# A change to a kernel

A Trainium2 kernel in raw Bass. Each change is traced through the code before it is run; then its result is given, and at the end why.

## The inputs

From the reference program:

~~~python
D_MODEL = 1024
BATCH = 1
SEQ = 512
DEPTH = 1
N_MIXERS = 2
N_ATTN_LAYERS = (DEPTH + N_MIXERS - 1) // N_MIXERS
N_FOURIER_LAYERS = DEPTH // N_MIXERS
N_DIFF_HEADS = 8
DIFF_HEAD_DIM = D_MODEL // N_DIFF_HEADS // 2
DIFF_V_DIM = 2 * DIFF_HEAD_DIM
Q_BLOCK = 128
N_FOURIER_GROUPS = 4
FOURIER_GROUP_DIM = D_MODEL // N_FOURIER_GROUPS
N_EXPERT_GROUPS = 4
EXPERTS_PER_GROUP = 4
N_EXPERTS = N_EXPERT_GROUPS * EXPERTS_PER_GROUP
EXPERT_TOP_K = 2
D_EXPERT = D_MODEL // 2
N_ADA = 6
ADA_INIT_SCALE = 0.5
EPS = 1e-6
DEPTH_2 = 2
N_ATTN_HEADS = 8
HEAD_DIM = D_MODEL // 16
ATTN_DIM = N_ATTN_HEADS * HEAD_DIM
FORGET_BIAS_MEAN = 3.0
POOL_WINDOWS = (2, 4, 8, 16)
N_POOL_GROUPS = len(POOL_WINDOWS)
POOL_GROUP_DIM = D_MODEL // 8
POOL_DIM = N_POOL_GROUPS * POOL_GROUP_DIM
EVEN_IN_DIM = 3 * ATTN_DIM + N_ATTN_HEADS + POOL_DIM
EVEN_MIX_DIM = ATTN_DIM + POOL_DIM
CONV_DIM = D_MODEL
CONV_WIDTH = 31
D_FF = 2816
FFN_CONV_WIDTH = 3
N_EVEN = (DEPTH_2 + 1) // 2
def setup_inputs(seed=0):
    out = dict(first_inputs(seed))
    for name, value in second_inputs(seed + 1).items():
        if name != "x":
            out[name + "_2"] = value
    return out
def setup_inputs(seed=0):
    import zlib
    import numpy as np
    out = dict(_drawn_inputs(seed))
    spreads = {}
    factors = {'norm_mix': 5.969,
     'norm_ffn': 4.306,
     'attn_lam_q1': 200.0,
     'attn_lam_k1': 53.16,
     'attn_lam_q2': 8.0,
     'attn_lam_k2': 8.0,
     'attn_subln': 6.316,
     'router_group_b': 8.0,
     'router_expert_b': 8.0,
     'even_q_norm_g_2': 6.118,
     'even_k_norm_g_2': 4.964,
     'odd_dw_b_2': 3.254,
     'odd_ln_b_2': 6.627,
     'ffn_conv_b_2': 3.172}
    for name, (base, spread) in spreads.items():
        noise = np.random.default_rng([zlib.crc32(name.encode()), seed]).standard_normal(out[name].shape)
        drawn = base * np.exp(spread * noise) if base else spread * noise
        out[name] = __import__('jax').numpy.asarray(drawn.astype(out[name].dtype))
    for name, factor in factors.items():
        out[name] = (out[name] * factor).astype(out[name].dtype)
    return out
~~~

## The kernel

This version passes the check below. Parts that the changes do not touch are left out, as marked.

~~~python
from contextlib import ExitStack
import concourse.bass as bass
from concourse import mybir
F32 = mybir.dt.float32
F32R = mybir.dt.float32r
I32 = mybir.dt.int32
U32 = mybir.dt.uint32
ALU = mybir.AluOpType
ACT = mybir.ActivationFunctionType
AX = mybir.AxisListType
P = 128
T = 512
NT = T // P
D = 1024
KC = D // P
H = 8
DH = 64
NE = 16
NG = 4
# ... lines 20 to 22 left out
FC = FF // P
WIN = (2, 4, 8, 16)
TAPS = 31
# ... lines 26 to 30 left out
LAST_FIRST = [KC - 1, KC - 2] + list(range(KC - 2))
A_GROUPS = 32 // SLOTS
STREAM_B = 180
POOL_TAPS = 10
# ... lines 35 to 38 left out
class Cols:
    def __init__(self, widths):
        self.at, self.n = {}, 0
        for name, w in widths:
            self.at[name] = (self.n, w)
            self.n += w
    def __getitem__(self, name):
        a, w = self.at[name]
# ... lines 47 to 53 stand in the diff
              ("ln_g", KC), ("ln_b", KC), ("dw_w", KC * TAPS), ("ffn_norm", 2 * KC),
              ("ffn_w", 2 * FC * 2 * 3), ("ffn_b", 2 * FC * 2)])
class Stream:
    def __init__(self, sem, name, src, raw, hi, lo, continues=None, groups=0):
        self.src, self.raw, self.hi, self.lo, self.groups = src, raw, hi, lo, groups
        if continues is not None:
# ... lines 60 to 66 left out
    def load(self, sp, i, c, src_i=None):
        s = c % SLOTS
        j = i if src_i is None else src_i
        i = i + self.groups
        src = self.src[j:j + 1, s] if isinstance(j, int) else self.src[bass.ds(j, 1), s]
        sp.wait_ge(self.lo_done, i * SLOTS + (c + 1))
        sp.dma_start(self.raw[:, s, :], src).then_inc(self.loaded[s], 16)
# ... lines 74 to 85 left out
    def ready(self, pe, i, c):
# ... lines 87 to 92 left out
def build(nc, a, out):
    ctx = ExitStack()
    with ctx:
        def sb(name, shape, dt=F32, stack=ctx):
            return stack.enter_context(nc.sbuf_tensor(name, shape, dt))
        def sem(name):
            return ctx.enter_context(nc.semaphore(name))
        const = sb("const", [P, CONST.n])
# ... lines 101 to 106 left out
        w_lo = sb("w_lo", [P, SLOTS, 1024], F32R)
        tmp = sb("tmp", [P, 4, T])
        ones = sb("ones", [P, P])
        mod = sb("mod", [P, 6 * KC])
# ... lines 111 to 120 stand in the diff
        iota_r = sb("iota_r", [P, P])
        src_e = sb("src_e", [P, 1], U32)
        dst_e = sb("dst_e", [P, 1], U32)
        pool_carrier = sb("pool_carrier", [P, 4])
# ... lines 125 to 128 left out
        at_r = sb("at_r", [P, 2, 2])
        at_c = sb("at_c", [P, 2, 1])
        lam_prod = sb("lam_prod", [P, 2])
        lam_exp = sb("lam_exp", [P, 2])
        neg_lam = sb("neg_lam", [P, 2])
        subln = sb("subln", [P, 1])
        o_ssq = sb("o_ssq", [P, NT, H])
        o_std = sb("o_std", [P, NT, H])
        o_r = sb("o_r", [P, NT, H])
        with ExitStack() as st:
            ada = sb("ada", [P, 4, 2, 2048], stack=st)
            ada_acc = sb("ada_acc", [P, 2048], stack=st)
        with ExitStack() as st:
            qk = sb("qk", [P, 2 * H, T], stack=st)
            v = sb("v", [P, NT, D], stack=st)
            with ExitStack() as st2:
                adb = sb("adb", [P, 2, 2 * D], stack=st2)
                adb_acc = sb("adb_acc", [P, 2, 2 * D], stack=st2)
# ... lines 147 to 149 left out
            o = sb("o", [P, NT, D], stack=st)
# ... lines 151 to 188 left out
        with ExitStack() as st:
            with ExitStack() as st2:
                h32 = sb("h32", [P, KC, T], stack=st2)
# ... lines 192 to 197 stand in the diff
            e_hid = sb("e_hid", [P, FE], stack=st)
            hid_hi = sb("hid_hi", [P, FEC, P], F32R, stack=st)
            hid_lo = sb("hid_lo", [P, FEC, P], F32R, stack=st)
            e_y = sb("e_y", [P, D], stack=st)
# ... lines 202 to 212 left out
        h_dram = nc.dram_tensor("h_dram", (T, D), F32, kind="Internal").ap()
        y_dram = nc.dram_tensor("y_dram", (2 * T, D), F32, kind="Internal").ap()
        ps = ctx.enter_context(nc.psum_tensor("ps", [P, 8, T], F32))
        SSQ, RB = 7, 6
        def C(name, i=0, w=None):
            s = CONST[name]
            return const[:, s] if w is None else const[:, s.start + i:s.start + i + w]
        def PR(name, i=0, w=None):
            s = PARAM[name]
            return param[:, s] if w is None else param[:, s.start + i:s.start + i + w]
        def PR_at(name, i, per=1, off=0):
            s = PARAM[name]
            at = i * per + (s.start + off)
            return param[:, at:at + 1] if isinstance(i, int) else param[:, bass.ds(at, 1)]
# ... lines 227 to 229 left out
        def sems(names):
            return [sem(n) for n in names.split()]
        in_const, in_x = sems("in_const in_x")
        in_ada = [sem(f"in_ada{q}") for q in range(4)]
        in_adb = [sem(f"in_adb{s}") for s in range(2)]
        ones_done, cond_done = sems("ones_done cond_done")
# ... lines 236 to 242 stand in the diff
        hd_ready, s_ready, s_free, nm_ready, exp_ready = sems("hd_ready s_ready s_free nm_ready exp_ready")
        r_ready, c_ready, a1_ready, a_ready = sems("r_ready c_ready a1_ready a_ready")
        tr_ready, pt_ready, o_ready, o_copied, o_squared = sems("tr_ready pt_ready o_ready o_copied o_squared")
        o_std_done, o_r_done, o_scaled, o_tr = sems("o_std_done o_r_done o_scaled o_tr")
        h32_done, h_turned, h_tok_done, h_stored, logits_done = sems("h32_done h_turned h_tok_done h_stored logits_done")
        route, route_sel, route_exp, route_pos, rounds_done = sems("route route_sel route_exp route_pos rounds_done")
        onehot_done, slots_done, slot_idx, iota_done, idx_ready = sems("onehot_done slots_done slot_idx iota_done idx_ready")
        gathered, e_turned, e_hi_done, e_lo_done = sems("gathered e_turned e_hi_done e_lo_done")
        silu_done, hid_done, hid_turned, hid_hi_done, hid_lo_done = sems(
            "silu_done hid_done hid_turned hid_hi_done hid_lo_done")
        y_evicted, scattered, y_free, y_added, y_turned = sems("y_evicted scattered y_free y_added y_turned")
        y_loaded = in_ada
        out_sem = sem("out_sem")
        w2_in, q2_done, q2_sq, q2_ssq, q2_std, q2_r, q2_rrep, q2_rb, k2_done = sems(
            "w2_in q2_done q2_sq q2_ssq q2_std q2_r q2_rrep q2_rb k2_done")
        v2_done, u2_zero, u2_done, wf_hi_done, wf_done = sems("v2_done u2_zero u2_done wf_hi_done wf_done")
        f_rows, f_copied = sems("f_rows f_copied")
        f_mm, f_step, f_exp, f_cum, f_turned, c_rows_done = sems("f_mm f_step f_exp f_cum f_turned c_rows_done")
        win_step, win_done, mix_step, mixed_done, pool_mm = sems("win_step win_done mix_step mixed_done pool_mm")
        g_hd, g_ck, g_nck, g_s, g_free, g_nm, g_exp, g_r, g_p = sems(
            "g_hd g_ck g_nck g_s g_free g_nm g_exp g_r g_p")
        g_tr, g_pt, g_o, g_hi, g_lo = sems("g_tr g_pt g_o g_hi g_lo")
        tap0, tap1, conv_done, silu2, gv_done, ghi_done, glo_done, down_done = sems(
            "tap0 tap1 conv_done silu2 gv_done ghi_done glo_done down_done")
        diag_done, pe_taps, merge_step = sems("diag_done pe_taps merge_step")
        glu_zero, part_zero, sig_done, glu_done, dve_tap, prod_done, part_step, part_done, centred, ln_silu = sems(
# ... lines 269 to 271 left out
        def _(sp):
# ... lines 273 to 300 left out
            for n, m in enumerate(LAST_FIRST):
                sp.wait_ge(x_new, 6 * KC + n + 1)
                sp.dma_start(out[:, m], x[:, m]).then_inc(out_sem, 16)
            sp.wait_ge(out_sem, 16 * KC)
        @block.scalar
        def _(act):
            norm = [0]
# ... lines 308 to 315 stand in the diff
            def split_and_square(stream, i, c0, blocks, n, ready):
                for c in range(KC + 1):
                    if c < blocks:
                        stream.split_hi(act, i, c0 + c + AHEAD)
                    if c:
# ... lines 321 to 328 stand in the diff
                    if bias is None:
                        ins = act.activation(h_hi[:, k], tmp[:, k % 4], ACT.Copy)
                    else:
                        ins = act.activation(h_hi[:, k], tmp[:, k % 4], ACT.Identity, bias=bias(k))
                    ins.then_inc(hhi_done, 1)
            act.wait_ge(in_const, 48)
            act.activation(cond[:], PR("c"), ACT.Silu).then_inc(cond_done, 1)
            act.wait_ge(in_x, 16)
            rms_squares(0)
            rms_std(0)
# ... lines 339 to 341 left out
            hi_parts(0, bias=lambda k: mod[:, k:k + 1])
            with act.Fori(0, 2 * H // SLOTS) as i:
                for c in range(SLOTS):
                    sa.split_hi(act, i, c + AHEAD)
                    sa.multiplied(act, i, c)
                    act.activation(qk[:, bass.ds(i * SLOTS + c, 1)], ps[:, c % 2:c % 2 + 1], ACT.Copy,
                                   scale=const[:, bass.ds(i * SLOTS + (c + CONST["qkscale"].start), 1)])\
# ... lines 349 to 356 left out
            act.activation(lam_exp[:], ps[:, RB, 0:2], ACT.Exp).then_inc(lam_e, 1)
            def exps(i, t):
                for half in range(2):
                    act.wait_ge(nm_ready, i * 8 + (t + 1))
                    act.activation(at_p[:, t % 2 * 2 + half], at_p[:, t % 2 * 2 + half], ACT.Exp,
                                   bias=at_nm[:, t % 2, half:half + 1],
                                   accum_out=at_sum[:, t % 2, half:half + 1]).then_inc(exp_ready, 1)
# ... lines 364 to 389 left out
            act.activation(o_std[:], o_ssq[:], ACT.Sqrt, bias=C("eps"), scale=1.0 / P).then_inc(o_std_done, 1)
            for k in range(KC):
                act.wait_ge(o_tr, k + 1)
                act.activation(h_hi[:, k], ps[:, k % 4], ACT.Copy, scale=subln[:, 0:1]).then_inc(hhi_done, 1)
# ... lines 394 to 436 left out
            with act.Fori(0, n_rounds) as r:
# ... lines 438 to 448 left out
                expert_act(r, NE - 1)
                i = r * EXPERT_GROUPS + (EXPERT_GROUPS - 1)
                hidden_hi(r * NE + (NE - 1))
# ... lines 452 to 461 stand in the diff
            for c in range(AHEAD):
                sb_.split_hi(act, 0, c)
            hi_parts(2 * KC)
            with act.Fori(0, 2) as i:
                for c in range(SLOTS):
# ... lines 467 to 470 left out
                    act.activation(qk_sq[:, bass.ds(i * SLOTS + c, 1)], k2[:, bass.ds(i * SLOTS + c, 1)], ACT.Square)\
# ... lines 472 to 478 left out
            act.activation(qk_std[:].rearrange("p k t j -> p (k t j)"), ps[:, SSQ, 0:KC * NT * 2], ACT.Sqrt,
                           bias=C("eps")).then_inc(q2_std, 1)
# ... lines 481 to 483 left out
            for c in range(SLOTS):
# ... lines 485 to 487 left out
                if c == 0:
                    act.wait_ge(f_step, 2)
                    act.activation(fl[:, 2], fl[:, 1], ACT.Exp, scale=-1.0).then_inc(f_exp, 1)
# ... lines 491 to 509 left out
            def g_out_hi(i, t):
                j, q = t // NT, t % NT
                rows, cols = slice(j * DH, (j + 1) * DH), slice(q * P, (q + 1) * P)
                act.wait_ge(g_o, i * 8 + (2 + t + 1))
                dst = h_hi[rows, i:i + 1, cols] if isinstance(i, int) else h_hi[rows, bass.ds(i, 1), cols]
                act.activation(dst, ps[rows, 6 + t % 2:7 + t % 2, 0:P], ACT.Copy).then_inc(g_hi, 1)
# ... lines 516 to 535 left out
            for c in range(NG):
                act.wait_ge(pool_mm, c + 1)
                act.activation(h_hi[:, NG + c], ps[:, 2 + c % 2], ACT.Copy, scale=PR("pool_scale", c, 1)).then_inc(hhi_done, 1)
            split_and_square(sb_, 4, 0, KC, 4, 3 * KC)
            def ffn_act(f, n, t_at, i0, c0):
                rms_std(n)
                hi_parts(t_at)
                with act.Fori(0, 2 * FC // SLOTS) as it:
                    for c in range(SLOTS):
# ... lines 545 to 548 left out
                        act.activation(tmp[:, c], ps[:, c], ACT.Identity,
                                       scale=PR_at("ffn_w", it, 6, 3 * p + (f * 2 + val) * 3 * FC + 2),
                                       bias=PR_at("ffn_b", it, 2, p + (f * 2 + val) * FC)).then_inc(tap0, 1)
                        if val:
                            act.wait_ge(conv_done, it * 4 + (f * 2 * FC + 4 + c))
                            act.activation(tmp[:, c - 1], tmp[:, c - 1], ACT.Silu).then_inc(silu2, 1)
                            act.wait_ge(gv_done, it * 2 + (f * FC + p + 1))
                            act.activation(gv_hi[:, bass.ds(it * 2 + p, 1)], tmp[:, c:c + 1], ACT.Copy).then_inc(ghi_done, 1)
# ... lines 557 to 567 left out
            with act.Fori(0, KC // 2) as it:
                for c in range(SLOTS):
                    sb_.split_hi(act, it + 22, 2 + c + AHEAD)
                    if c % 2:
# ... lines 572 to 576 left out
                        for j in range(PE_TAPS):
                            act.activation(diag[:, p, j], C("ident"), ACT.Copy,
                                           scale=PR_at("dw_w", it, 2 * TAPS, p * TAPS + POOL_TAPS + j))\
                               .then_inc(diag_done, 1)
                        act.wait_ge(glu_done, it * 2 + (2 + p + 1))
                        for j in range(POOL_TAPS):
                            act.wait_ge(part_step, it * (2 * POOL_TAPS) + (p * POOL_TAPS + j + 1))
                            act.activation(prod[:, (p * POOL_TAPS + j) % 4], glu[:, p, j:j + T], ACT.Copy,
                                           scale=PR_at("dw_w", it, 2 * TAPS, p * TAPS + j)).then_inc(prod_done, 1)
            rms_squares(7, ready=0, src=conv, sem=centred)
            rms_std(7)
            for k in range(KC):
                act.wait_ge(t_done, 5 * KC + k + 1)
                act.activation(act_out[:, k], tmp[:, k % 4], ACT.Silu, bias=PR("ln_b", k, 1)).then_inc(ln_silu, 1)
                act.wait_ge(ln_silu, k + 1)
                act.activation(h_hi[:, k], act_out[:, k], ACT.Copy).then_inc(hhi_done, 1)
            split_and_square(sb_, 26, 2, KC, 8, 5 * KC)
            ffn_act(1, 8, 6 * KC, 28, 2)
        @block.tensor
# ... lines 596 to 614 stand in the diff
                hi, lo = w
                a_hi = h_hi[:, k] if src_hi is None else src_hi
                a_lo = h_lo[:, k] if src_lo is None else src_lo
                pe.matmul(dst, hi, a_hi, start=first, stop=False, skip_group_check=True)
                pe.matmul(dst, hi, a_lo, start=False, stop=False, skip_group_check=True)
                return pe.matmul(dst, lo, a_hi, start=False, stop=last, skip_group_check=True)
            def product_t(dst, w, k, t, first, last):
                hi, lo = w
                tok = slice(t * P, (t + 1) * P)
                pe.matmul(dst, h_hi[:, k, tok], hi, start=first, stop=False, skip_group_check=True)
                pe.matmul(dst, h_lo[:, k, tok], hi, start=False, stop=False, skip_group_check=True)
                return pe.matmul(dst, h_hi[:, k, tok], lo, start=False, stop=last, skip_group_check=True)
            pe.sem_inc(sa.used, SLOTS)
            pe.sem_inc(sq_free, 4)
            pe.wait_ge(ones_done, 1)
            pe.wait_ge(in_const, 48)
            rms_sums(0)
            pe.wait_ge(ada_step, KC)
            for m in range(2 * KC):
                last = pe.matmul(ps[:, SSQ, 16 + m:17 + m], ada_acc[:, m * P:(m + 1) * P], ones[:, 0:1],
                                 start=True, stop=True, skip_group_check=True)
            last.then_inc(ada_cols, 1)
            with pe.Fori(0, 2 * H // SLOTS) as i:
                for c in range(SLOTS):
                    sa.ready(pe, i, c)
# ... lines 640 to 661 left out
            pe.matmul(ps[:, RB, 0:2], ones[0:DH, :], lam_prod[0:DH, :], start=True, stop=True,
                      skip_group_check=True).then_inc(lam_mm, 1)
# ... lines 664 to 713 left out
            for i in range(6, 8):
                for c in range(SLOTS):
                    m = (i - 6) * SLOTS + c
                    sa.ready(pe, i, c)
                    if m >= 2:
                        pe.wait_ge(x_new, m - 1)
# ... lines 720 to 741 left out
            first = True
            for t in range(NT):
                for j in range(t + 1):
                    pe.matmul(ps[:, RB, t * NE:(t + 1) * NE], C("before") if j == t else ones[:], r16[:, 0, j],
                              start=first, stop=(j == t), skip_group_check=True)
                    first = False
# ... lines 748 to 801 left out
            with pe.Fori(0, n_rounds) as r:
                with pe.Fori(0, NE // 2) as m:
                    for s in range(2):
                        pe.wait_ge(onehot_done, r * NE + m * 2 + (s + 1))
                        for t in range(NT):
                            last = pe.matmul(ps[:, SSQ, bass.ds(m * 8 + s * 4, 4)], onehot[:, s, t],
                                             tok_table[:, t, bass.ds(m * 2 + s, 1)], start=(t == 0), stop=(t == NT - 1),
                                             skip_group_check=True)
# ... lines 810 to 827 left out
            for t in range(NT):
                pe.wait_ge(y_added, t + 1)
                for k in LAST_FIRST:
                    ins = pe.transpose(ps[:, k, t * P:(t + 1) * P], y_tok[:, 0, t, k * P:(k + 1) * P], C("ident"))
# ... lines 832 to 841 stand in the diff
                    pe.wait_ge(q2_done, i * SLOTS + (c + 1))
                    for k in range(KC):
                        if c == 0:
                            parts_made(k, 2 * KC)
                        last = product(ps[:, c % 2], sb_.parts(c, k), k, k == 0, k == KC - 1)
                    last.then_inc(sb_.used, 1)
            for c in range(SLOTS):
                sb_.ready(pe, 2, c)
# ... lines 850 to 854 left out
            for m in range(KC):
                pe.wait_ge(q2_sq, m + 1)
                for t in range(NT):
                    at = (m * NT + t) * 2
                    last = pe.matmul(ps[:, SSQ, at:at + 2], qk_sq[:, m, t * P:(t + 1) * P], C("half"), start=True,
                                     stop=True, skip_group_check=True)
# ... lines 861 to 872 left out
            def running_sum():
                pe.wait_ge(f_step, 4)
                first = True
                for t in range(NT):
                    for j in range(t + 1):
                        last = pe.matmul(ps[:, RB, (NT + t) * H:(NT + t + 1) * H], C("upto") if j == t else ones[:],
                                         fl[:, 4, j * H:(j + 1) * H], start=first, stop=(j == t), skip_group_check=True)
                        first = False
# ... lines 881 to 907 left out
            def g_neg_c(h, bank):
                pe.wait_ge(g_nck, h + 1)
                rows = c_rows[0:H, h] if isinstance(h, int) else c_rows[0:H, bass.ds(h, 1)]
                pe.matmul(ps[:, 2 + bank], ones[0:H, :], rows, start=True, stop=True, skip_group_check=True)\
                  .then_inc(g_ck, 1)
            def g_scores(i, t):
# ... lines 914 to 920 left out
                pe.matmul(ps[:, t % 2, q * P:(q + 1) * P], C("ident"), C("causal"), start=False, stop=True,
                          skip_group_check=True).then_inc(g_s, 1)
# ... lines 923 to 959 left out
            def project(i, c0, x_at, norm, h_at=0):
                for m in range(KC):
                    sb_.ready(pe, i, c0 + m)
                    if m >= 2:
                        pe.wait_ge(x_new, x_at + m - 1)
# ... lines 965 to 972 left out
            for g in range(NG):
# ... lines 974 to 976 left out
                pe.matmul(ps[:, 2 + g % 2], w_pool[:, g], win[:, g, 16:], start=True, stop=True,
                          skip_group_check=True).then_inc(pool_mm, 1)
# ... lines 979 to 1008 left out
            pe.wait_ge(x_new, 4 * KC + 2)
            rms_sums(5)
            pe.wait_ge(x_new, 5 * KC)
            def taps(q, p):
                pe.wait_ge(glu_done, q + 3)
                pe.wait_ge(diag_done, (q + 1) * PE_TAPS)
                pe.wait_ge(sq_done, q + (MEAN * KC - 1))
# ... lines 1016 to 1019 left out
            def chunk_pair(it, first):
                for c in range(SLOTS):
                    sb_.ready(pe, it + 22, 2 + c)
                    pe.wait_ge(glu_done, it * 2 + (c // 2 + 1))
                    for k in range(KC):
                        if first and c == 0:
# ... lines 1026 to 1028 left out
                    if c == 1 and not first:
# ... lines 1030 to 1039 left out
            rms_sums(MEAN, src=conv, first=KC - 2)
            pe.wait_ge(centred, KC)
            rms_sums(7)
            project(26, 2, 5 * KC, 8, 5 * KC + NG)
            ffn_pe(1, 8, 6 * KC + NG, 28, 2)
        @block.vector
        def _(dve):
# ... lines 1047 to 1059 stand in the diff
                                             op0=ALU.mult, op1=ALU.mult).then_inc(t_done, 1)
                def lo(k):
                    dve.wait_ge(hhi_done, h_at + k + 1)
                    if bias is None:
                        ins = dve.tensor_tensor(h_lo[:, k], tmp[:, k % 4], h_hi[:, k].bitcast(F32), ALU.subtract)
                    else:
                        ins = dve.scalar_tensor_tensor(out=h_lo[:, k], in0=tmp[:, k % 4], scalar=bias(k),
                                                       in1=h_hi[:, k].bitcast(F32), op0=ALU.add, op1=ALU.subtract)
                    ins.then_inc(hlo_done, 1)
                chunk(0)
                chunk(1)
                for k in range(KC):
                    lo(k)
                    if k + 2 < KC:
                        chunk(k + 2)
            dve.memset(ones[:], 1.0).then_inc(ones_done, 1)
# ... lines 1076 to 1079 left out
            for n in range(2):
                dve.tensor_tensor(lam_prod[0:DH, n:n + 1], PR("lam", 2 * n, 1)[0:DH], PR("lam", 2 * n + 1, 1)[0:DH],
                                  ALU.mult).then_inc(lam_step, 1)
            dve.wait_ge(cond_done, 1)
            for k in range(KC):
                dve.wait_ge(in_ada[k // 2], 16)
                if k == 0:
                    ins = dve.tensor_scalar(ada_acc[:], ada[:, 0, 0], cond[:, 0:1], None, ALU.mult)
# ... lines 1088 to 1100 left out
            dve.wait_ge(rb_done, 1)
# ... lines 1102 to 1127 left out
            dve.tensor_scalar(subln[:], PR("subln"), 1.0 - LAM_INIT, None, ALU.mult).then_inc(lam_step, 1)
# ... lines 1129 to 1143 left out
            def combined(i, t):
                s = t % 2
                dve.wait_ge(exp_ready, i * 16 + 2 * (t + 1))
                dve.reciprocal(at_r[:, s], at_sum[:, s]).then_inc(r_ready, 1)
# ... lines 1148 to 1172 left out
            dve.reciprocal(o_r[:], o_std[:]).then_inc(o_r_done, 1)
# ... lines 1174 to 1184 left out
            for m in range(KC):
# ... lines 1186 to 1189 left out
                dve.scalar_tensor_tensor(out=x[:, m], in0=ps[:, 4 + m % 2], scalar=mod[:, 2 * KC + m:2 * KC + m + 1],
                                         in1=x[:, m], op0=ALU.mult, op1=ALU.add).then_inc(x_new, 1)
            rms_spread(1)
            dve.wait_ge(rb_done, 2)
# ... lines 1194 to 1259 left out
            dve.tensor_scalar(iota_r[:], C("iota"), 1.0, None, ALU.add).then_inc(iota_done, 1)
# ... lines 1261 to 1293 left out
            with dve.Fori(0, n_rounds) as r:
# ... lines 1295 to 1302 left out
                dve.tensor_copy(slot_table[:].rearrange("p e f -> p (e f)"), ps[:, SSQ, 0:4 * NE]).then_inc(slot_idx, 1)
# ... lines 1304 to 1325 left out
            for t in range(NT):
                dve.wait_ge(y_loaded[t], 16 + 32)
                dve.tensor_tensor(y_tok[:, 0, t], y_tok[:, 0, t], y_tok[:, 1, t], ALU.add).then_inc(y_added, 1)
            for n, k in enumerate(LAST_FIRST):
# ... lines 1330 to 1350 stand in the diff
            dve.wait_ge(q2_std, 1)
            dve.reciprocal(qk_r[:], qk_std[:]).then_inc(q2_r, 1)
            dve.wait_ge(q2_r, 1)
            def qk_spread(m):
                dve.tensor_copy(tmp[:, 2 + m % 2].rearrange("p (t j c) -> p (t j) c", t=NT, j=2),
                                over(qk_r[:, m].rearrange("p t j -> p (t j)"), 2, [P, 2 * NT, DH])).then_inc(q2_rrep, 1)
            qk_spread(0)
            for m in range(KC):
                if m == 2:
                    dve.wait_ge(f_mm, 1)
                    dve.tensor_tensor(fl[:, 0].rearrange("p (t h) -> p t h", t=NT),
                                      ps[:, RB, 0:NT * H].rearrange("p (t h) -> p t h", t=NT),
                                      over(PR("b_f"), 1, [P, NT, H]), ALU.add).then_inc(mix_step, 1)
# ... lines 1364 to 1373 left out
                if m == 4:
                    dve.wait_ge(f_cum, 1)
                    dve.tensor_copy(cq[:].rearrange("p t h -> p (t h)"), ps[:, RB, NT * H:2 * NT * H]).then_inc(f_step, 1)
# ... lines 1377 to 1405 left out
            def g_normed(i, t):
                n = (t % NT + 1) * P
                dve.wait_ge(g_exp, i * 8 + (t + 1))
                dve.reciprocal(at_r[:, t % 2, 0:1], at_sum[:, t % 2, 0:1]).then_inc(g_r, 1)
# ... lines 1410 to 1412 left out
            def g_out_lo(i, t):
                j, q = t // NT, t % NT
                rows, cols = slice(j * DH, (j + 1) * DH), slice(q * P, (q + 1) * P)
                at = slice(i, i + 1) if isinstance(i, int) else bass.ds(i, 1)
# ... lines 1417 to 1434 left out
            for g in range(NG):
                dve.wait_ge(win_done, g + 1)
                w = win[:, g]
                dve.tensor_tensor(fix16[:, g % 2], w[:, 16:32], C("invcount", 16 * g, 16), ALU.mult).then_inc(mix_step, 1)
# ... lines 1439 to 1449 left out
            def add_projected(i, c0):
                for m in range(KC):
                    sb_.split_lo(dve, i, c0 + m + AHEAD)
                    sb_.multiplied(dve, i, c0 + m)
                    dve.tensor_tensor(x[:, m], ps[:, m % 2], x[:, m], ALU.add).then_inc(x_new, 1)
            add_projected(4, 0)
            def ffn_dve(f, n, h_at, i0, c0):
                rms_spread(n)
                dve.wait_ge(rb_done, n + 1)
                normalise(h_at, lambda k: PR("ffn_norm", f * KC + k, 1))
                def lo_part(it, p):
                    dve.wait_ge(ghi_done, it * 2 + (f * FC + p + 1))
                    at = bass.ds(it * 2 + p, 1)
                    dve.tensor_tensor(gv_lo[:, at], tmp[:, 2 * p + 1:2 * p + 2], gv_hi[:, at].bitcast(F32), ALU.subtract)\
                       .then_inc(glo_done, 1)
                with dve.Fori(0, 2 * FC // SLOTS) as it:
                    for c in range(SLOTS):
# ... lines 1467 to 1469 left out
                        for tap in (1, 0):
# ... lines 1471 to 1473 left out
                            dve.scalar_tensor_tensor(
                                out=tmp[:, c, back:], in0=ps[:, c, 0:T - back],
                                scalar=PR_at("ffn_w", it, 6, 3 * p + (f * 2 + val) * 3 * FC + tap),
                                in1=tmp[:, c, back:], op0=ALU.mult, op1=ALU.add).then_inc(tap1 if tap else conv_done, 1)
                        if val:
                            dve.wait_ge(silu2, it * 2 + (f * FC + p + 1))
                            dve.wait_ge(conv_done, it * 4 + (f * 2 * FC + 4 + c + 1))
                            dve.tensor_tensor(tmp[:, c], tmp[:, c - 1], tmp[:, c], ALU.mult).then_inc(gv_done, 1)
# ... lines 1482 to 1488 left out
                for n, m in enumerate(LAST_FIRST):
# ... lines 1490 to 1493 left out
                    dve.tensor_tensor(x[:, m], ps[:, m], x[:, m], ALU.add).then_inc(x_new, 1)
# ... lines 1495 to 1498 left out
            dve.wait_ge(rb_done, 6)
# ... lines 1500 to 1503 left out
            def at(ap, q):
                return ap[:, q:q + 1] if isinstance(q, int) else ap[:, bass.ds(q, 1)]
            def merge(q, p, step):
# ... lines 1507 to 1515 left out
                dve.tensor_tensor(at(conv, q), at(conv, q), part_of, ALU.add)\
                   .then_inc(sq_done if step == 2 else merge_step, 1)
            def conv_pair(it, first):
                for c in range(SLOTS):
                    sb_.split_lo(dve, it + 22, 2 + c + AHEAD)
                    if c % 2:
# ... lines 1522 to 1528 left out
                        for n in range(DVE_TAPS):
                            j = POOL_TAPS + PE_TAPS + n
                            dst = odd[:, p:p + 1] if n % 2 else at(conv, q)
                            src = glu[:, p:p + 1, j:j + T]
# ... lines 1533 to 1551 left out
            dve.wait_ge(rb_done, MEAN + 1)
            for k in range(KC):
                dve.tensor_tensor(conv[:, k], conv[:, k], ps[:, RB], ALU.subtract).then_inc(centred, 1)
            rms_spread(7)
            dve.wait_ge(rb_done, 8)
# ... lines 1557 to 1569 left out
        def _(pool):
            def settle(slot):
                return pool.tensor_tensor(pool_carrier[:, slot:slot + 1], C("one"), C("one"), ALU.mult)
# ... lines 1573 to 1578 left out
            def stage_head(i, j, wait=True):
# ... lines 1580 to 1582 left out
                one = (lambda ap, n: ap[:, n]) if isinstance(i, int) else (lambda ap, n: ap[:, bass.ds(n, 1)])
                pool.tensor_copy(hd_qk[:, j, 0], one(qk, h)).then_inc(hd_ready, 1)
                pool.tensor_copy(hd_qk[:, j, 1], one(qk, h + H)).then_inc(hd_ready, 1)
# ... lines 1586 to 1635 left out
            def g_stage(i, j, wait=True):
# ... lines 1637 to 1639 left out
                one = (lambda ap, n: ap[:, n]) if isinstance(i, int) else (lambda ap, n: ap[:, bass.ds(n, 1)])
                pool.tensor_copy(hd2_qk[:, j, 0], one(k2, i)).then_inc(g_hd, 1)
                pool.tensor_copy(hd2_qk[:, j, 1], one(k2, i + KC // 2)).then_inc(g_hd, 1)
# ... lines 1643 to 1648 left out
            for g in range(NG):
                pool.wait_ge(u2_done, g + 1)
                src, w = u2[:, g], 1
                for d in range(g + 1):
# ... lines 1653 to 1660 left out
                    src, w = dst, 2 * w
# ... lines 1662 to 1664 left out
            pool.wait_ge(x_new, 5 * KC)
# ... lines 1666 to 1670 left out
            with pool.Fori(0, KC // 2) as it:
                for p in range(2):
                    for j in range(POOL_TAPS):
# ... lines 1674 to 1676 left out
                        if j == 0:
                            pool.wait_ge(sq_done, it * 2 + (MEAN * KC + p - 1))
# ... lines 1679 to 1682 left out
def columns(v):
    import numpy as np
    return np.ascontiguousarray(np.reshape(v, (-1, P)).T)
def constants():
    import numpy as np
    p = np.arange(P)[:, None]
    c = np.arange(P)[None, :]
    f = np.zeros((P, CONST.n), np.float32)
    f[:, CONST["ident"]] = p == c
    f[:, CONST["before"]] = p < c
    f[:, CONST["upto"]] = p <= c
    f[:, CONST["dist"]] = np.abs(p - (np.arange(2 * T - P)[None, :] - (T - P)))
    f[:, CONST["causal"]] = np.where(c <= p, 0.0, -BIG)
    f[:, CONST["iota"]] = c
    f[:, CONST["slope"]] = -2.0 ** (-8.0 * np.arange(1, H + 1) / H)
    f[:, CONST["qkscale"]] = np.repeat([DH ** -0.5, 1.0], H)
    f[:, CONST["pri"]] = NG - np.arange(NG)
    f[:, CONST["tok"]] = p + P * np.arange(NT)
    f[:, CONST["invcount"]] = np.concatenate([1.0 / np.minimum(np.arange(1, 17), w) for w in WIN])
# ... lines 1702 to 1707 stand in the diff
    return w.reshape(k, P, m, P).transpose(2, 1, 0, 3).reshape(m, P, k * P)
def by_rows(w, n):
    r = 1024 // n
    return w.reshape(-1, r, P, n).transpose(0, 2, 1, 3).reshape(-1, P, 1024)
def expert_blocks(gate, up, down):
    import numpy as np
    gu = [np.concatenate([by_rows(gate[e], FE), by_rows(up[e], FE)]) for e in range(NE)]
    dn = [by_rows(down[e], D) for e in range(NE)]
    order = [gu[0]]
    for e in range(1, NE):
        order += [gu[e], dn[e - 1]]
    return np.concatenate(order + [dn[NE - 1]]).reshape(-1, SLOTS, P, 1024)
def pairs(w, n):
    return by_columns(w).reshape(2, n, P, -1).transpose(1, 0, 2, 3).reshape(2 * n, P, -1)
def stream_b(g):
    import numpy as np
    w = g["even_w_in_2"][0]
    ffn = [[pairs(g["ffn_w_up_2"][f], FC), by_rows(g["ffn_w_down_2"][f], D)] for f in range(2)]
    return np.concatenate([by_columns(w[:, :2 * T]), by_rows(w[:, 2 * T:3 * T], T), by_columns(w[:, 3 * T + H:]),
                           by_columns(g["even_w_out_2"][0]), *ffn[0], pairs(g["odd_w_pw1_2"][0], KC),
                           by_columns(g["odd_w_pw2_2"][0]), *ffn[1]]).reshape(-1, SLOTS, P, 1024)
def kernel(**inputs):
    import numpy as np
    import concourse.bacc as bacc
    from concourse.bass_utils import run_bass_kernel_spmd as run
    g = {k: np.asarray(v) for k, v in inputs.items()}
    par = np.zeros((P, PARAM.n), np.float32)
# ... lines 1735 to 1778 left out
~~~

## The check

Each version is built for the chip and then run in the instruction-level simulator with its race detector on. The run must end, and the outputs must be finite and agree with the reference within bounds. A version can fail by a data race, a semaphore race, a deadlock, NaN or inf, wrong values, a read of memory that it has not written, or a refusal by the build. The simulator fills memory that was never written with NaN and refuses most reads of bytes that still belong to an earlier tile.

## Change 1, to the kernel above

~~~diff
--- before.py
+++ after.py
@@ -47,7 +47,7 @@
         return slice(a, a + w)
 CONST = Cols([("ident", P), ("before", P), ("upto", P), ("dist", 2 * T - P), ("causal", P),
               ("iota", P), ("slope", H), ("qkscale", 2 * H), ("pri", NG), ("tok", NT),
-              ("invcount", NG * 16), ("eps", 1), ("half", 2), ("one", 1)])
+              ("invcount", NG * 16), ("eps", 1), ("half", 2), ("one", 1), ("pick", NT * P)])
 PARAM = Cols([("c", KC), ("ada_b", 6 * KC), ("norm_mix", KC), ("norm_ffn", KC), ("norm_final", KC),
               ("subln", 1), ("lam", 4), ("router_b", NG + NE), ("even_norm", KC), ("b_f", H),
               ("q_norm", 1), ("k_norm", 1), ("pool_scale", NG), ("odd_norm", KC), ("dw_b", KC),
@@ -111,10 +111,11 @@
         scale1 = sb("scale1", [P, KC])
         scale2 = sb("scale2", [P, KC])
         cond = sb("cond", [P, KC])
-        std = sb("std", [P, NT])
-        rstd = sb("rstd", [P, NT])
+        gain_e = sb("gain_e", [P, KC])
+        scrap = sb("scrap", [P, 1])
         at_p = tmp
         junk = sb("junk", [P, 2, P])
+        std, rstd = junk[:, 0], junk[:, 1]
         w_r = sb("w_r", [P, KC, NG + NE])
         rounds = sb("rounds", [P, 1], I32)
         rounds_f = sb("rounds_f", [P, 4])
@@ -192,6 +193,7 @@
                 h_tok = sb("h_tok", [P, NT, D], stack=st2)
             y_tok = sb("y_tok", [P, 2, NT, D], stack=st)
             e_x = sb("e_x", [P, D], stack=st)
+            rms_t = e_x[:, 0:4 * P].rearrange("p (n c) -> p n c", n=4)
             e_hi = sb("e_hi", [P, KC, P], F32R, stack=st)
             e_lo = sb("e_lo", [P, KC, P], F32R, stack=st)
             e_silu = sb("e_silu", [P, FE], stack=st)
@@ -236,7 +238,7 @@
         ada_step, ada_cols, mod_done = sems("ada_step ada_cols mod_done")
         adb_step, adb_cols = sems("adb_step adb_cols")
         x_new, sq_done, sq_free = sems("x_new sq_done sq_free")
-        std_done, rstd_done, rrep_done, rb_done = sems("std_done rstd_done rrep_done rb_done")
+        std_done, rstd_done, rms_step, rb_done = sems("std_done rstd_done rms_step rb_done")
         t_done, hhi_done, hlo_done = sems("t_done hhi_done hlo_done")
         acc_free, v_out = sems("acc_free v_out")
         lam_step, lam_mm, lam_e = sems("lam_step lam_mm lam_e")
@@ -308,8 +310,21 @@
             def rms_square(n, j, k, ready=None, src=x, sem=x_new):
                 if ready is not None:
                     act.wait_ge(sem, ready + j + 1)
+                if j == KC - 2:
+                    sqrt_table()
                 act.wait_ge(sq_free, KC * n + j + 1)
                 act.activation(tmp[:, j % 4], src[:, k], ACT.Square).then_inc(sq_done, 1)
+            def two_squares(ready):
+                for j, k in enumerate(LAST_FIRST):
+                    if j == KC - 2:
+                        sqrt_table()
+                    act.wait_ge(x_new, ready + j + 1)
+                    for half in range(2):
+                        act.wait_ge(sq_free, KC * 2 + 2 * j + half + 1)
+                        act.activation(tmp[:, (2 * j + half) % 4], x[:, k], ACT.Square,
+                                       scale=PR("norm_final", k, 1) if half else 1.0).then_inc(sq_done, 1)
+            def sqrt_table():
+                act.activation(scrap[:], C("one"), ACT.Sqrt)
             def rms_squares(n, ready=None, src=x, order=range(KC), sem=x_new):
                 for j, k in enumerate(order):
                     rms_square(n, j, k, ready, src, sem)
@@ -321,8 +336,7 @@
                         rms_square(n, c - 1, c - 1, ready)
             def rms_std(n):
                 act.wait_ge(sq_free, 4 + KC * (n + 1))
-                act.activation(std[:], ps[:, SSQ, 0:NT], ACT.Sqrt, bias=C("eps"), scale=1.0 / D)\
-                   .then_inc(std_done, 1)
+                act.activation(std, ps[:, SSQ, 0:P], ACT.Sqrt, bias=C("eps"), scale=1.0 / D).then_inc(std_done, 1)
             def hi_parts(at, bias=None):
                 for k in range(KC):
                     act.wait_ge(t_done, at + k + 1)
@@ -452,10 +466,11 @@
                 for c in range(AHEAD, SLOTS):
                     sm.split_hi(act, i, c)
                 evict_y(i, 3, r * NE + (NE - 1))
-            rms_squares(2, ready=KC, order=LAST_FIRST)
-            rms_std(2)
-            rms_squares(3, ready=2 * KC)
-            rms_std(3)
+            two_squares(KC)
+            act.wait_ge(sq_free, 4 + KC * 4)
+            act.activation(std, ps[:, SSQ, 0:P], ACT.Sqrt, bias=C("eps"), scale=1.0 / D).then_inc(std_done, 1)
+            act.wait_ge(rms_step, 2)
+            act.activation(std, rms_t[:, 1], ACT.Sqrt, bias=C("eps")).then_inc(std_done, 1)
             act.sem_inc(q2_done, 2)
             act.wait_ge(w2_in, 32)
             act.activation(wf_hi[:], w_f[:], ACT.Copy).then_inc(wf_hi_done, 1)
@@ -596,19 +611,22 @@
         def _(pe):
             def rms_sum(n, k, src=None):
                 pe.wait_ge(sq_done, KC * n + k + 1)
-                sq = tmp[:, k % 4] if src is None else src[:, k]
+                sum_of(tmp[:, k % 4] if src is None else src[:, k], 0, k == 0, k == KC - 1)
+            def sum_of(sq, at, first, end):
                 for t in range(NT):
-                    last = pe.matmul(ps[:, SSQ, t:t + 1], sq[:, t * P:(t + 1) * P], ones[:, 0:1],
-                                     start=(k == 0 and t == 0), stop=(k == KC - 1), skip_group_check=True)
+                    last = pe.matmul(ps[32 * t:32 * (t + 1), SSQ, at:at + P], ones[:, 0:32], sq[:, t * P:(t + 1) * P],
+                                     start=first, stop=end, skip_group_check=True, tile_position=(0, 32 * t))
                 last.then_inc(sq_free, 1)
+            def spread(rows, bank):
+                for t in range(NT):
+                    last = pe.matmul(ps[:, bank, t * P:(t + 1) * P], C("pick", t * P, P), rows, start=True, stop=True,
+                                     skip_group_check=True)
+                last.then_inc(rb_done, 1)
             def rms_sums(n, src=None, first=0):
                 for k in range(first, KC):
                     rms_sum(n, k, src)
-                pe.wait_ge(rrep_done, n + 1)
-                for t in range(NT):
-                    last = pe.matmul(ps[:, RB, t * P:(t + 1) * P], tmp[:, 3, t * P:(t + 1) * P], C("ident"),
-                                     start=True, stop=True, skip_group_check=True)
-                last.then_inc(rb_done, 1)
+                pe.wait_ge(rstd_done, n + 1)
+                spread(rstd, RB)
             def parts_made(k, at):
                 pe.wait_ge(hlo_done, at + k + 1)
             def product(dst, w, k, first, last, src_hi=None, src_lo=None):
@@ -832,10 +850,15 @@
                     if t == NT - 1:
                         ins.then_inc(y_turned, 1)
             pe.wait_ge(x_new, KC + 2)
-            rms_sums(2)
+            for j in range(KC):
+                for half in range(2):
+                    pe.wait_ge(sq_done, 2 * KC + 2 * j + half + 1)
+                    sum_of(tmp[:, (2 * j + half) % 4], half * P, j == 0 and not half, j == KC - 1)
+            pe.wait_ge(rstd_done, 4)
+            spread(rstd, RB)
+            spread(rms_t[:, 2], RB - 1)
             pe.wait_ge(sm.used, n_rounds * (12 * NE) + SLOTS * (A_GROUPS + 1))
             pe.sem_inc(sb_.used, SLOTS)
-            rms_sums(3)
             with pe.Fori(0, 2) as i:
                 for c in range(SLOTS):
                     sb_.ready(pe, i, c)
@@ -1047,13 +1070,10 @@
             def rms_spread(n, mean=False):
                 if mean:
                     dve.wait_ge(sq_free, 4 + KC * (n + 1))
-                    dve.tensor_scalar(rstd[:], ps[:, SSQ, 0:NT], 1.0 / D, None, ALU.mult).then_inc(rstd_done, 1)
+                    dve.tensor_scalar(rstd, ps[:, SSQ, 0:P], 1.0 / D, None, ALU.mult).then_inc(rstd_done, 1)
                 else:
                     dve.wait_ge(std_done, n + 1 - (n > MEAN))
-                    dve.reciprocal(rstd[:], std[:]).then_inc(rstd_done, 1)
-                dve.wait_ge(rstd_done, n + 1)
-                dve.tensor_copy(tmp[:, 3].rearrange("p (t c) -> p t c", t=NT),
-                                rstd[:].unsqueeze(2).broadcast_to([P, NT, P])).then_inc(rrep_done, 1)
+                    dve.reciprocal(rstd, std).then_inc(rstd_done, 1)
             def normalise(h_at, gain, bias=None):
                 def chunk(k):
                     dve.scalar_tensor_tensor(out=tmp[:, k % 4], in0=x[:, k], scalar=gain(k), in1=ps[:, RB],
@@ -1330,21 +1350,31 @@
                 dve.wait_ge(y_turned, n + 1)
                 dve.scalar_tensor_tensor(out=x[:, k], in0=ps[:, k], scalar=mod[:, 5 * KC + k:5 * KC + k + 1],
                                          in1=x[:, k], op0=ALU.mult, op1=ALU.add).then_inc(x_new, 1)
-            rms_spread(2)
-            dve.wait_ge(rb_done, 3)
-            for k in range(KC):
-                dve.scalar_tensor_tensor(out=x[:, k], in0=x[:, k], scalar=PR("norm_final", k, 1), in1=ps[:, RB],
-                                         op0=ALU.mult, op1=ALU.mult).then_inc(x_new, 1)
+            dve.tensor_tensor(gain_e[:], PR("norm_final"), PR("even_norm"), ALU.mult)
+            dve.wait_ge(std_done, 3)
+            dve.reciprocal(rms_t[:, 2], std).then_inc(rstd_done, 1)
+            dve.wait_ge(rstd_done, 3)
+            dve.scalar_tensor_tensor(out=rms_t[:, 0], in0=ps[:, SSQ, P:2 * P], scalar=1.0 / D, in1=rms_t[:, 2],
+                                     op0=ALU.mult, op1=ALU.mult).then_inc(rms_step, 1)
+            dve.wait_ge(rms_step, 1)
+            dve.tensor_tensor(rms_t[:, 1], rms_t[:, 0], rms_t[:, 2], ALU.mult).then_inc(rms_step, 1)
+            dve.wait_ge(std_done, 4)
+            dve.reciprocal(rms_t[:, 3], std).then_inc(rms_step, 1)
+            dve.wait_ge(rms_step, 3)
+            dve.tensor_tensor(rstd, rms_t[:, 3], rms_t[:, 2], ALU.mult).then_inc(rstd_done, 1)
             dve.wait_ge(sm.lo_done, n_rounds * (12 * NE) + SLOTS * (A_GROUPS + 1))
             dve.sem_inc(sb_.lo_done, SLOTS)
-            rms_spread(3)
-            dve.wait_ge(rb_done, 4)
-            normalise(2 * KC, lambda k: PR("even_norm", k, 1))
+            dve.wait_ge(rb_done, 3)
+            normalise(2 * KC, lambda k: gain_e[:, k:k + 1])
             dve.wait_ge(wf_hi_done, 1)
             dve.tensor_tensor(wf_lo[:], w_f[:], wf_hi[:].bitcast(F32), ALU.subtract).then_inc(wf_done, 1)
             dve.tensor_scalar(gain_q[:], PR("q_norm"), DH ** -0.5, None, ALU.mult).then_inc(f_step, 1)
             for c in range(AHEAD):
                 sb_.split_lo(dve, 0, c)
+            dve.wait_ge(rb_done, 4)
+            for k in range(KC):
+                dve.scalar_tensor_tensor(out=x[:, k], in0=x[:, k], scalar=PR("norm_final", k, 1), in1=ps[:, RB - 1],
+                                         op0=ALU.mult, op1=ALU.mult).then_inc(x_new, 1)
             with dve.Fori(0, 3) as i:
                 for c in range(SLOTS):
                     sb_.split_lo(dve, i, c + AHEAD)
@@ -1702,6 +1732,7 @@
     f[:, CONST["eps"]] = EPS
     f[:, CONST["half"]] = (p // DH == np.arange(2)) / DH
     f[:, CONST["one"]] = 1.0
+    f[:, CONST["pick"]] = np.repeat(p == 32 * np.arange(NT)[None, :], P, 1)
     return f
 def by_columns(w):
     k, m = w.shape[0] // P, w.shape[1] // P
~~~

### Trace

1. Hunks in order.
- CONST gains `pick`, 512 columns (2 KiB per partition).
- `std` and `rstd` become `junk[:, 0]` and `junk[:, 1]`, 128 columns each; `gain_e` and `scrap` are new.
- `rms_t` is a view of four 128-column rows in `e_x`.
- `rrep_done` gives way to `rms_step`.
- ACT: `sqrt_table` and `two_squares`; `rms_std` reads SSQ 0:128; norms 2 and 3 are fused.
- PE: sums land in four 32-partition quadrants of SSQ; `spread` uses `pick`; a second spread goes to bank 5.
- DVE: `rms_spread` shrinks; the fused chain is added; the update of `x` moves behind `normalise`.
- Host: the `pick` values.

2. Are the new matmuls well formed? `ps[32 * t:32 * (t + 1), SSQ, at:at + P]` takes `ones[:, 0:32]` as stationary operand (K=128, M=32) and 128 moving columns. The output starts at partition 32t, which agrees with `tile_position=(0, 32 * t)`; the Trainium skill's tensor page asks for exactly that match. Row p of quadrant t holds the sum over features of token block t. The four t values fill all 128 partitions, so `std` over 128 partitions reads only written values.

3. Does a start flag wipe a partial sum? For one norm, `first` is true at k=0 for every t, and each t owns its own quadrant. For the fused norm, j=0 half=0 starts columns 0:128 of the quadrant. Half=1 at j=0 writes columns 128:256 with start false. The PSUM page says `first_mm` clears the whole bank on that quadrant, so half=1 finds clear bits and overwrites. At j=1 through 7 both halves add. No second start occurs, so the sums hold.

4. Does `spread` recover the row? `np.repeat(p == 32 * arange(NT), P, 1)` is [128, 512]; block t is one only on row 32t. `C("pick", t * P, P)` as stationary operand gives out[m, c] = rows[32t, c], the value for token tP+c in every partition. All other rows are finite copies, so no NaN times zero arises.

5. Arithmetic of the fused norm. r1 = 1/std goes to `rms_t[:, 2]`. Half 1 squares x times `norm_final`, so columns P:2P hold S = sum g²x². `rms_t[:, 0]` is S/D·r1 and `rms_t[:, 1]` is S/D·r1², the mean square of the normalised x. The second Sqrt adds eps, and `rms_t[:, 3]` is r2. `rstd` is r2·r1. `normalise` computes x·(norm_final·even_norm)·r1·r2 on the old x, which is the two norms in sequence. Later x becomes x·norm_final·r1 from bank 5. Values agree.

6. Counts of squares. PE first adds 4 to `sq_free`. At norm 2, 16 sums are done, so `sq_free` is 20. First square: wait 17; j=2 half=0: wait 21, met after the first new sum frees slot 0; the last, j=7 half=1: wait 32. After 16 sums it is 36, and the std wait is `4 + KC * 4` = 36. PE waits 17 up to 32 on `sq_done`. The next norm, n=4, starts at 33. These agree.

7. Counts of the small semaphores. Norms 0 and 1 leave `std_done`, `rstd_done` and `rb_done` at 2. ACT makes `std_done` 3; DVE makes `rstd_done` 3, `rms_step` 1 and 2; ACT waits 2 and makes `std_done` 4; DVE makes `rms_step` 3, then `rstd_done` 4. PE waits 4, then `rb_done` 3 and 4. Norm 4 waits 5 on each. `x_new` still rises by 8 here, to 24.

8. Does ACT overwrite `std` while DVE reads it? The second Sqrt follows `rms_step` 2, which DVE posts after its reciprocal. DVE's read of SSQ P:2P follows `std_done` 3, so ACT has left that bank, and PE has finished its sums. No two engines meet in bank 7.

9. Bank 5. The transposes fill all banks. The last of the squares needs `x_new` to reach 16, so bank 5 has been drained before `spread(rms_t[:, 2], RB - 1)`. DVE reads bank 5 after `rb_done` 4, late. Can PE write it again first? The Fori over i=0,1 uses `ps[:, c % 2]`. Work at `sb_.ready(pe, 2, c)` needs lo parts that DVE makes in its Fori, after the bank 5 reads. Closed by that order.

10. Bank 7's wider range against the `ada` columns at 16+m: PE issues those after `rms_sums(0)`, whose wait on `rstd_done` follows the Sqrt read. In the slot rounds, bank 7 is reused only after later chains. The second `ada` set has its lines left out; its columns cannot be checked.

11. Is x overwritten too early? DVE's eight `chunk` calls read x before the moved update, and DVE's `hhi_done` waits in `lo` cover them through `t_done` and ACT; ACT's squares ended before `rb_done` 3. ACT's later squares of x wait on `x_new` beyond 3·KC. Is there a cycle? Before the update DVE waits for `wf_hi_done`; ACT gives it after `w2_in` 32, whose load and its wait are left out. ACT's `split_hi` and DVE's first `split_lo` need loads allowed by `dve.sem_inc(sb_.lo_done, SLOTS)`, which precedes them, and `sb_.used`, which PE adds after it has issued its spreads. No printed wait closes a cycle.

12. `tmp`. Removing `rrep_done` removes the write to `tmp[:, 3]`. `normalise` writes `tmp` only after `rb_done`, by which time PE has read all squares. Its users keep the `t_done` and `hhi_done` waits.

13. `gain_e` is written with no increment and read by the same engine as a scalar pointer. The vector page warns that an immediately following read is stale, and that one intervening operation or a semaphore cures it. Here several vector operations and waits on later DVE increments, such as `rstd_done` 3, lie between. `scrap` is only written, all on ACT, and never read.

14. Aliases. `rms_t` sits in `e_x`, which is allocated in `st`. Its last expert reader is PE's turning of the token block, which the output chain to `y_turned` follows. Buffers of another scope may share those bytes; q2 results are copied only after PE products that are issued behind both spreads. Early writers there, such as `w_f` or the zeroing of `u2`, have their waits left out. Other users of `junk` are left out as well.

15. Space: `const` grows by 2048 bytes, `gain_e` and `scrap` by a few dozen, with the old `std` and `rstd` gone. The whole total cannot be formed from what is printed.

16. No printed line leads to a failure. The riskiest access is the late bank 5 read, closed by the DVE order ahead of its Fori. What remains is an unprinted neighbour of `e_x` or `junk`, giving a race, or the 2 KiB of space. The forecast is a pass.

Verdict before the run: it passes the check (chance of passing: 77 in 100).

### Result

The version passed the check. It also gave the right result on a Trainium2 chip.

## Why change 1 passed

A near version failed with a data race:

~~~text
RaceCondition: Single-core race (core 0)
WRITE(tmp) without proper synchronization with prior op READ(tmp) which is PE instruction #2831, but this WRITE is only synchronized with PE instructions through #2827.
Prior Instruction I-4270 :  PE Matmult out=[dt.float32@ps_set+2944:[[4096, 128], [1, 128]]] in=[dt.float32@tmp_set+1792:[[2048, 128], [1, 128]], dt.float32@const_set+2020:[[2148, 128], [1, 128]]] start_tensor_calc=True stop_tensor_calc=True tile_size=(128, 128) tile_position=(0, 0)  update:S[rb_done]++1
[cut]
~~~

From that version to this one:

~~~diff
--- before.py
+++ after.py
@@ -113,4 +113,5 @@
         cond = sb("cond", [P, KC])
         gain_e = sb("gain_e", [P, KC])
+        scrap = sb("scrap", [P, 1])
         at_p = tmp
         junk = sb("junk", [P, 2, P])
@@ -133,5 +134,4 @@
         neg_lam = sb("neg_lam", [P, 2])
         subln = sb("subln", [P, 1])
-        rms_t = tmp[:, 3].rearrange("p (n c) -> p n c", n=4)
         o_ssq = sb("o_ssq", [P, NT, H])
         o_std = sb("o_std", [P, NT, H])
@@ -194,4 +194,5 @@
             y_tok = sb("y_tok", [P, 2, NT, D], stack=st)
             e_x = sb("e_x", [P, D], stack=st)
+            rms_t = e_x[:, 0:4 * P].rearrange("p (n c) -> p n c", n=4)
             e_hi = sb("e_hi", [P, KC, P], F32R, stack=st)
             e_lo = sb("e_lo", [P, KC, P], F32R, stack=st)
@@ -310,8 +311,12 @@
                 if ready is not None:
                     act.wait_ge(sem, ready + j + 1)
+                if j == KC - 2:
+                    sqrt_table()
                 act.wait_ge(sq_free, KC * n + j + 1)
                 act.activation(tmp[:, j % 4], src[:, k], ACT.Square).then_inc(sq_done, 1)
             def two_squares(ready):
                 for j, k in enumerate(LAST_FIRST):
+                    if j == KC - 2:
+                        sqrt_table()
                     act.wait_ge(x_new, ready + j + 1)
                     for half in range(2):
@@ -320,5 +325,5 @@
                                        scale=PR("norm_final", k, 1) if half else 1.0).then_inc(sq_done, 1)
             def sqrt_table():
-                act.activation(cond[0:1, 0:1], C("one")[0:1], ACT.Sqrt)
+                act.activation(scrap[:], C("one"), ACT.Sqrt)
             def rms_squares(n, ready=None, src=x, order=range(KC), sem=x_new):
                 for j, k in enumerate(order):
~~~

The easiest place to break was the second broadcast, `spread(rms_t[:, 2], RB - 1)`. PE issues it after `spread(rstd, RB)`, while DVE waits only `rb_done` 3, the increment of the first spread, before `normalise(2 * KC, ...)` rewrites all four `tmp` rows.

The near version had `rms_t = tmp[:, 3]...`. Its message names the read: `tmp_set+1792` is 3·512 + 256, which is `rms_t[:, 2]`, and `ps_set+2944` is 5·512 + 384, the last token block in bank 5. The write was ordered only through PE #2827. Four matmuls per spread put that at the last matmul of the first spread. The writer is not named; it is likely `chunk(3)`, writing `tmp[:, 3]`.

Here `rms_t = e_x[:, 0:4 * P]...` takes the row out of the buffer that `normalise` writes, so the wait on 3 need cover only the RB bank it reads. The read of bank 5 has its own `dve.wait_ge(rb_done, 4)`. The deciding rule, from the message, is that a write must be ordered after the earlier PE read of the same bytes.

The trace in hindsight. The forecast was right. Step 14 decides: it sees that `rms_t` lives in `e_x`, with its earlier reader done and its later reuse behind the spreads. Step 12 clears only the squares in `tmp`; neither step says that the wait on `rb_done` 3 leaves the second spread's source unordered, so the near hazard is closed only by implication. The pass settles the `e_x` and `junk` doubts of steps 14 and 16 and the space doubt of step 15, and step 10's unseen columns. Steps 9, 10, 11 and 14 rested partly on left-out lines.

To carry over. When two broadcasts share one counting semaphore and the consumer waits only for the first, check that nothing it then writes holds the source of the second.
